# A change to a kernel

A Trainium2 kernel in raw Bass. Each change is traced through the code before it is run; then its result is given, and at the end why.

## The inputs

From the reference program:

~~~python
D_MODEL = 1024
BATCH = 1
SEQ = 256
DEPTH = 2
HEAD_DIM = 64
LRU_WIDTH = D_MODEL // 2
LRU_BLOCKS = LRU_WIDTH // HEAD_DIM
SB_HEADS = D_MODEL // 256
FOX_HEADS = D_MODEL // 256
SB_WIDTH = SB_HEADS * HEAD_DIM
FOX_WIDTH = FOX_HEADS * HEAD_DIM
D_MIX = LRU_WIDTH + SB_WIDTH + FOX_WIDTH
CONV_WIDTH = 4
LRU_C = 8.0
D_FF = 2816
Q_BLOCK = 128
N_SUB = 3
EPS = 1e-6
SPLIT_SIZES = (LRU_WIDTH, LRU_WIDTH,
               SB_WIDTH, SB_WIDTH, SB_WIDTH,
               FOX_WIDTH, FOX_WIDTH, FOX_WIDTH,
               FOX_HEADS)
N_IN = sum(SPLIT_SIZES)
SPLIT_POINTS = tuple(int(v) for v in np.cumsum(SPLIT_SIZES)[:-1])
CHUNK = 64
NEG_INF = -1e30
N_MIXERS = 4
GROUP_W = D_MODEL // N_MIXERS
D_MIX_2 = N_MIXERS * GROUP_W
POOL_WINDOWS = (2, 4, 8, 16)
N_POOL_GROUPS = len(POOL_WINDOWS)
POOL_GROUP = GROUP_W // N_POOL_GROUPS
CA_HEADS = GROUP_W // HEAD_DIM
CA_LEFT_CHUNKS = 8
CA_MAX_REL = 256
CA_REL_SIZE = CHUNK + CA_MAX_REL
SA_HEADS = GROUP_W // HEAD_DIM
def setup_inputs(seed=0):
    out = dict(first_inputs(seed))
    for name, value in second_inputs(seed + 1).items():
        if name != "x":
            out[name + "_2"] = value
    return out
def setup_inputs(seed=0):
    import zlib
    import numpy as np
    out = dict(_drawn_inputs(seed))
    spreads = {}
    factors = {'b_rgate': 8.0,
     'b_igate': 8.0,
     'g_mix_2': 3.311,
     'pool_scale_2': 4.66,
     'ca_rel_2': 2.877,
     'mla_g_cq_2': 8.0,
     'mla_g_ckv_2': 7.61,
     'g_group_2': 4.321,
     'g_ffn_2': 4.576}
    for name, (base, spread) in spreads.items():
        noise = np.random.default_rng([zlib.crc32(name.encode()), seed]).standard_normal(out[name].shape)
        drawn = base * np.exp(spread * noise) if base else spread * noise
        out[name] = jnp.asarray(drawn.astype(out[name].dtype))
    for name, factor in factors.items():
        out[name] = (out[name] * factor).astype(out[name].dtype)
    return out
~~~

## The kernel

This version passes the check below. Parts that the changes do not touch are left out, as marked.

~~~python
from contextlib import ExitStack
import numpy as np
import concourse.bass as bass
from concourse import mybir
F32 = mybir.dt.float32
F32R = mybir.dt.float32r
ALU = mybir.AluOpType
ACT = mybir.ActivationFunctionType
AX = mybir.AxisListType
D = 1024
S = 256
KD = 8
NF = 22
EPS = 1e-6
# ... lines 15 to 22 left out
def columns(spec):
    at, out = 0, {}
    for name, n in spec:
        out[name] = at
        at += n
    return out, at
CONST_SPEC = [("bd", 128), ("ntri", 128), ("partner", 96), ("rev", 128), ("cos", 256), ("sin", 256),
              ("cnt", 512), ("causal", 128), ("nones", 128), ("chunk", 256), ("sbpos", 128), ("sb01", 128),
              ("ident", 128), ("ones", 128), ("eps", 1), ("one", 1)]
CONST, NCONST = columns(CONST_SPEC)
FIRST = CONST["ident"]
VEC_SPEC = [("gfinal", 8), ("lam", 8), ("c", 8)]
for _l in range(2):
    VEC_SPEC += [(f"bada{_l}", 72), (f"gnorm{_l}", 24), (f"convw{_l}", 16), (f"convb{_l}", 4), (f"br{_l}", 4),
                 (f"bi{_l}", 4), (f"gmix{_l}", 8), (f"gqk{_l}", 2), (f"bf{_l}", 1),
                 (f"bmod{_l}", 48), (f"g2mix{_l}", 8), (f"gcq{_l}", 2), (f"gckv{_l}", 1),
                 (f"ggroup{_l}", 8), (f"gffn{_l}", 8), (f"wf{_l}", 32)]
VEC, NVEC = columns(VEC_SPEC)
SUBS = [("ffn", 0, 0), ("mix1", 0, 1), ("ffn", 0, 2), ("ffn", 1, 0), ("mix1", 1, 1), ("ffn", 1, 2),
        ("mix2", 0, 0), ("ffn", 0, 1), ("mix2", 1, 0), ("ffn", 1, 1)]
NSUB = len(SUBS)
# ... lines 44 to 47 left out
FFN_AT = {n: j for j, n in enumerate(n for n in range(NSUB) if SUBS[n][0] == "ffn")}
# ... lines 49 to 58 left out
def ada_halves(n, t):
    halves = range(2 * ADA_N[n])
    ticks = NF - 3 if n == NSUB - 1 else NTICK["ffn"] - 3
    return [half_panel(n, q) for q in halves if 3 + q * ticks // len(halves) == t]
def build(nc, A):
    ctx = ExitStack()
    with ctx:
# ... lines 66 to 69 left out
        PS = ctx.enter_context(nc.psum_tensor("PS", [128, 8, 512], F32))
# ... lines 71 to 79 left out
        SQ = sb("SQ", [128, KD, S])
# ... lines 81 to 84 left out
        VC = sb("VC", [128, NVEC])
        MOD = sb("MOD", [128, 240])
        AB = sb("AB", [128, 88])
        SM_ = sb("SMALL", [128, 188])
# ... lines 89 to 101 left out
        s_astep, s_dstep = sem("s_astep"), sem("s_dstep")
        s_xr, s_xg, s_xgl, s_fss, s_frs, s_fa, s_fd = (sem("s_" + k) for k in ("xr", "xg", "xgl", "fss", "frs", "fa", "fd"))
        s_cc, s_shift, s_row, s_flip = (sem("s_" + k) for k in ("cc", "shift", "row", "flip"))
        s_xt, s_x0, s_sq, s_ss, s_r = sem("s_xt"), sem("s_x0"), sem("s_sq"), sem("s_ss"), sem("s_r")
        s_xn, s_hh, s_hl = sem("s_xn"), sem("s_hh"), sem("s_hl")
        s_ab, s_yh, s_yl, s_psum, s_free, s_early = (sem("s_" + k) for k in ("ab", "yh", "yl", "psum", "free", "early"))
# ... lines 108 to 113 left out
        s_asc, s_amx, s_aex = sem("s_asc"), sem("s_amx"), sem("s_aex")
        s_atr, s_apt, s_apv = sem("s_atr"), sem("s_apt"), sem("s_apv")
# ... lines 116 to 130 left out
        def const(name, n=None, rows=128):
            n = n or dict(CONST_SPEC)[name]
            return CN[0:rows, CONST[name]:CONST[name] + n]
        def vec(name, i=0, n=1):
            return VC[:, VEC[name] + i:VEC[name] + i + n]
        ident, ones, bd, ntri, partner, rev, causal, nones = (const(n) for n in (
            "ident", "ones", "bd", "ntri", "partner", "rev", "causal", "nones"))
        eps = const("eps")
        ident1 = identr[:, :].bitcast(F32)
        one = const("one")
# ... lines 141 to 254 left out
        stat = [SM_[:, 32 + 16 * i:48 + 16 * i] for i in range(4)]
        spl = SM_[:, 96:112]
        rs0, rs1 = SM_[:, 0:2], SM_[:, 2:4]
# ... lines 258 to 310 left out
        def _(e):
# ... lines 312 to 317 left out
            for p, (kind, i, j) in enumerate(loads):
# ... lines 319 to 332 left out
                if kind == "ada":
                    name, k = ada_source(i)
                    e.dma_start(ring[:, p % NSLOT, :], A[name][k][:, D * j:D * j + D]).then_inc(s_slot[p % NSLOT], 16)
# ... lines 336 to 350 left out
        def _(e):
# ... lines 352 to 357 left out
            for buf in (FQ, FK, LX[:, :, 0:3]):
                e.memset(buf, 0.0).then_inc(s_zero1, 1)
            e.wait_ge(s_zero1, 2)
# ... lines 361 to 367 stand in the diff
                    e.tensor_tensor(SQ[:, c, :], SQ[:, c - 1, :], SQ[:, c, :], ALU.add).then_inc(s_psum, 1)
            def softplus():
                z, x, s_, q_, p_ = SM_[:, 128:136], SM_[:, 136:144], SM_[:, 164:172], SM_[:, 172:180], SM_[:, 180:188]
                count = 0
                def step(ins):
                    nonlocal count
                    count += 1
                    ins.then_inc(s_pstep, 1)
                    e.wait_ge(s_pstep, count)
                def ts(out, a, c1, c2, op0, op1=None):
                    return e.tensor_scalar(out, a, c1, c2, op0) if op1 is None else e.tensor_scalar(out, a, c1, c2, op0, op1)
# ... lines 379 to 382 left out
                step(ts(p_, q_, 1.0 / 15, 1.0 / 13, ALU.mult, ALU.add))
                for m in (11, 9, 7, 5, 3, 1):
                    step(e.tensor_tensor(p_, p_, q_, ALU.mult))
                    step(ts(p_, p_, 1.0 / m, None, ALU.add))
                step(e.tensor_tensor(p_, p_, s_, ALU.mult))
                step(ts(p_, p_, 2.0, None, ALU.mult))
                step(e.tensor_tensor(p_, p_, z, ALU.add))
                for l in range(2):
                    ts(spl[:, 8 * l:8 * l + 4], p_[:, 4 * l:4 * l + 4], 8.0, None, ALU.mult)
                    ts(spl[:, 8 * l + 4:8 * l + 8], p_[:, 4 * l:4 * l + 4], -8.0, None, ALU.mult)
                    last = ts(SM_[:, 156 + l:157 + l], vec(f"gqk{l}"), 0.125, None, ALU.mult)
# ... lines 394 to 400 left out
                def step(ins):
                    nonlocal count
                    count += 1
                    ins.then_inc(s_pwide, 1)
                    e.wait_ge(s_pwide, count)
# ... lines 406 to 426 left out
            for n, (kind, l, _) in enumerate(SUBS):
# ... lines 428 to 444 left out
                if n == 5:
                    e.wait_ge(s_zero2, 8)
# ... lines 447 to 454 stand in the diff
                return e.matmul(out, lhsT, rhs, start=start, stop=stop, skip_group_check=skip)
            def narrow(out, moving):
# ... lines 457 to 486 left out
            def sum_squares(m):
                e.wait_ge(s_psum, 7 * m)
                if m > 1:
                    e.wait_ge(s_r, m - 1)
                mm(PS[:, 6, 0:256], ones, SQ[:, KD - 1, :]).then_inc(s_ss, 1)
# ... lines 492 to 592 left out
            def turned_back(c):
                e.wait_ge(*((s_xg, c + 1) if c < KD - 1 else (s_xgl, 1)))
                for t in range(2):
                    last = e.transpose(PS[:, (6 if c < 4 else 0) + t, 128 * (c % 4):128 * (c % 4) + 128], XG[:, c, 128 * t:128 * t + 128], ident1)
# ... lines 597 to 607 stand in the diff
                for i in range(KD * kt):
                    c, k, g = i // kt, i % kt, i % 8
                    h = h0 + i // 8
# ... lines 611 to 624 left out
                        last.then_inc(s_half, 1)
                    elif k == kt - 1:
                        last.then_inc(s_op, 1)
# ... lines 628 to 638 stand in the diff
                for f in range(NF):
                    if f >= 5:
                        e.wait_ge(s_glu, NF * j + f - 4)
# ... lines 642 to 648 left out
            def mixer1(n):
                l = SUBS[n][1]
                a0, r0, p0, o0 = ATT0[n], TR0[n], PROJ0[n], OUT0[n]
# ... lines 652 to 687 left out
                def fox_turn(t):
                    e.wait_ge(s_aex, a0 + t + 1)
                    for kt in range(t + 1):
                        r = t + kt
                        if r == 2:
                            e.wait_ge(s_apt, r0 + 1)
# ... lines 694 to 696 left out
                def fox_values():
                    e.wait_ge(s_apt, r0 + 3)
                    e.wait_ge(s_proj, p0 + 9)
                    e.wait_ge(s_gnr, l + 1)
                    for t in range(2):
# ... lines 702 to 705 left out
                        last.then_inc(s_apv, 1)
                def stick_scores(p):
# ... lines 708 to 711 left out
                    for j in range(2):
                        rows = slice(64 * j, 64 * j + 64)
                        mm(PS[:, 2 + 2 * p + j, 256:384], SBK[rows, p, 128:256], SBQ[rows, p, 128:256],
                           start=False, stop=False, skip=True).then_inc(s_z, 1)
# ... lines 716 to 734 left out
                def recurrence_sums():
                    e.wait_ge(s_apt, r0 + 2)
# ... lines 737 to 777 left out
            def mixer2(n):
                l = SUBS[n][1]
                h0 = 2 * UNIT0[n]
                a0, r0, p0, o0 = ATT0[n], TR0[n], PROJ0[n], OUT0[n]
# ... lines 782 to 827 left out
                def latent_sums():
                    e.wait_ge(s_msq, l + 1)
                    for t in range(2):
                        for k in range(2):
                            mm(PS[:, 6, 256 + t:257 + t], MSQ[:, k, 128 * t:128 * t + 128], one, start=k == 0, stop=k == 1)
                    mm(PS[:, 6, 0:256], ones, MSQ[:, 2, :]).then_inc(s_mss, 1)
# ... lines 834 to 841 left out
                        last = mm(PS[:, 7, 256 * j:256 * j + 256], CKV[:, 128 * j:128 * j + 128], wv)
                    last.then_inc(s_mv, 1)
                def scores_free(a):
# ... lines 845 to 853 stand in the diff
                    for kt in range(t + 1):
                        last = mm(s4[:, h // 2, h % 2, 128 * kt:128 * kt + 128],
                                  table[kt][:, h, 128 * (t - kt):128 * (t - kt) + 128], rev, start=False, stop=kt == t, skip=True)
                    return last
                def sa_score(a, t):
                    m = 128 * (t + 1)
                    scores_free(a)
                    e.wait_ge(s_sel, 2 * l + t + 1)
                    s4 = score_pair(2, t)
                    for j in range(2):
                        mm(s4[:, :, j, :], identr[:, :], WKR[t][:, :].rearrange("p (o k) -> p o k", o=1).to_broadcast([128, 2, m]),
                           start=True, stop=False, skip=True)
                    for h in range(4):
                        rows = slice(64 * (h % 2), 64 * (h % 2) + 64)
                        mm(s4[:, h // 2, h % 2, :], SAQ[rows, h // 2, 128 * t:128 * t + 128], SAK[rows, 0:m], start=False, stop=False, skip=True)
# ... lines 869 to 871 left out
                def ca_score(a, t):
                    scores_free(a)
                    s4 = score_pair(2, t)
                    for h in range(4):
                        rows = slice(64 * (h % 2), 64 * (h % 2) + 64)
                        mm(s4[:, h // 2, h % 2, :], CAQ[rows, h // 2, 128 * t:128 * t + 128], CAK[rows, h // 2, 0:128 * (t + 1)],
                           start=h < 2, stop=False, skip=True)
                    for h in range(4):
                        last = toe(s4, t, h, TCA)
                    last.then_inc(s_asc, 1)
                def turn(a, t, r):
                    e.wait_ge(s_aex, a + 1)
                    for kt in range(t + 1):
                        if r + kt >= r0 + 2:
                            e.wait_ge(s_apt, r + kt - 1)
                        for h in range(4):
# ... lines 888 to 902 stand in the diff
                    e.wait_ge(s_pmixg, l + 1)
                    e.wait_ge(s_o, o)
                    for j in range(2):
# ... lines 906 to 911 left out
                def of_sa(kt, h):
# ... lines 913 to 935 left out
                def beside_caq():
                    mla_score(a0 + 1, 1)
                    e.wait_ge(s_relu, 6 * (l + 1))
                    turn(a0, 0, r0)
                def beside_cav():
                    turn(a0 + 1, 1, r0 + 1)
# ... lines 942 to 944 left out
                def beside_cak():
# ... lines 946 to 948 left out
                    attend(a0 + 2, 0, r0 + 4, o0 + 4, of_sa)
                    turned_out(n, o0 + 2)
                columns(n, 7, 1, 6, beside_caq)
                attend(a0, 0, r0 + 1, o0, of_mla)
                tokens(n, 8, 0, 7, beside_cav)
                attend(a0 + 1, 1, r0 + 3, o0 + 2, of_mla)
                turned_out(n, o0)
                turn(a0 + 2, 0, r0 + 3)
                columns(n, 9, 1, 8, beside_cak)
                turned_out(n, o0 + 3)
                turn(a0 + 3, 1, r0 + 4)
# ... lines 960 to 966 stand in the diff
                    5: (lambda: turned_out(n, o0 + 6),),
                    6: (lambda: turned_out(n, o0 + 7),),
# ... lines 969 to 972 left out
            for k in range(KD):
                last = e.transpose(PS[:, k // 4, 128 * (k % 4):128 * (k % 4) + 128], vec("c", k).to_broadcast([128, 128]), ident)
            last.then_inc(s_cspread, 1)
            e.wait_ge(s_xload, 16)
            def turned_in(rows, c, b):
                for t in range(2):
                    q = 256 * (c % 2) + 128 * t
                    last = e.transpose(PS[:, b, q:q + 128], rows[:, t, 128 * c:128 * c + 128], ident)
# ... lines 981 to 1013 left out
        def _(e):
            count = {"step": 0, "half": 0}
            def step(ins):
                count["step"] += 1
                ins.then_inc(s_astep, 1)
                e.wait_ge(s_astep, count["step"])
            def lnexp():
                e.preload_act_table_set(LNEXP)
            def hi_half(i):
# ... lines 1023 to 1029 left out
                e.activation(half_of(i)[0], slot_of(("half", i, 0))[:, 0:w], ACT.Copy).then_inc(s_hi, 1)
# ... lines 1031 to 1033 left out
            def gained(m, c):
# ... lines 1035 to 1039 left out
                e.activation(HH[:, c, 0:S], X[:, c, :], ACT.Copy, scale=AB[:, 8 * m + c:8 * m + c + 1]).then_inc(s_yh, 1)
            def square(m, c):
                e.activation(SQ[:, c, :], X[:, c, :], ACT.Square).then_inc(s_sq, 1)
            def norm(m):
# ... lines 1044 to 1046 left out
                e.activation(R[:, :], R[:, :], ACT.Exp, scale=-0.5).then_inc(s_r, 1)
# ... lines 1048 to 1056 left out
            def renewed(n, c):
# ... lines 1058 to 1068 left out
                if n + 1 == NSUB and c < KD - 1:
                    e.activation(XG[:, c, :], X[:, c, :], ACT.Copy, scale=vec("gfinal", c)).then_inc(s_xg, 1)
# ... lines 1071 to 1076 left out
            def ffn(n):
                j = FFN_AT[n]
                def rounded(f):
                    e.wait_ge(s_glu, NF * j + f + 1)
                    e.activation(AH[:, f, :], G6[:, 3 + f % 3, :], ACT.Copy).then_inc(s_ah, 1)
# ... lines 1082 to 1090 left out
                for f in range(2 if n > 0 else 0, NF):
# ... lines 1092 to 1099 left out
                    if n == 0 and f == 16:
                        e.wait_ge(s_const_rest, 16)
                        for exact, k in ((identr, "ident"), (causalr, "causal"), (sbposr, "sbpos")):
                            e.activation(exact[:, :], const(k), ACT.Copy).then_inc(s_exact, 1)
# ... lines 1104 to 1119 left out
            def tile_scale(n, o):
                ss, rs = SM_[:, 112 + o % 2:113 + o % 2], SM_[:, 114 + o % 2:115 + o % 2]
                e.wait_ge(s_o, o + 1)
                step(e.activation(JK, OT[o % 4], ACT.Square, accum_out=ss))
                step(e.activation(ss, ss, ACT.Ln, bias=eps, scale=1.0 / 256))
                e.activation(rs, ss, ACT.Exp, scale=-0.5).then_inc(s_oss, 1)
            def tile_out(n, o):
                at, t = OTILES[SUBS[n][0]][o - OUT0[n]]
                e.wait_ge(s_ot, o + 1)
                for c in range(2):
                    last = e.activation(YH[:, at + c, 128 * t:128 * t + 128], PS[:, turn_bank(n, o), 256 + 128 * c:384 + 128 * c], ACT.Copy,
                                        scale=vec(gains_of(n), at + c))
                last.then_inc(s_oh, 1)
            def mixer1(n):
                l = SUBS[n][1]
                u0, h0 = UNIT0[n], 2 * UNIT0[n]
                a0, r0, p0, o0 = ATT0[n], TR0[n], PROJ0[n], OUT0[n]
                def projected(u, out, b, scale=1.0):
                    e.wait_ge(s_half, h0 + 2 * u + 2)
                    e.activation(out, pair(b), ACT.Copy, scale=scale).then_inc(s_proj, 1)
                def gate_out(i):
                    e.wait_ge(s_gate, 4 * l + i + 1)
                    for g in range(2):
                        bias = VEC[f"br{l}"] + 4 * g + i
                        last = e.activation(G[:, i, g, :], PS[:, 2 + i, 256 * g:256 * g + 256], ACT.Sigmoid,
                                            bias=VC[:, bias:bias + 1], scale=1.0)
                    last.then_inc(s_sig, 1)
                def stick_logs(p):
# ... lines 1148 to 1151 left out
                    e.activation(l_, l_, ACT.Ln, bias=one, scale=1.0).then_inc(s_zl, 1)
                def stick_weights(p):
                    e.wait_ge(s_cum, 2 * l + p + 1)
                    e.activation(SBL[p], PS[:, 2 + 2 * p:4 + 2 * p, 0:384], ACT.Exp).then_inc(s_ze, 1)
                def exponents(t):
                    p3, s3, st = softmax_of(t), score_bank(n, (2, 4)[t], t), stat[t]
# ... lines 1158 to 1162 left out
                def by_keys(r):
                    e.wait_ge(s_atr, r0 + r + 1)
                    e.activation(PT[:, r, :], PS[:, 6 + r % 2, :], ACT.Copy).then_inc(s_apt, 1)
# ... lines 1166 to 1199 left out
                e.activation(F1, F1, ACT.Ln, bias=one[0:4, :], scale=1.0).then_inc(s_fln, 1)
# ... lines 1201 to 1207 left out
                e.activation(TT, TT, ACT.Exp, scale=0.5).then_inc(s_mult, 1)
                e.wait_ge(s_fxss, l + 1)
                for b in range(2):
                    half = sq[:, 2 * b:2 * b + 2, :]
                    step(e.activation(half, pair(6 + b), ACT.Ln, bias=eps, scale=1.0 / 64))
                    e.activation(half, half, ACT.Exp, scale=-0.5).then_inc(s_fxr, 1)
# ... lines 1214 to 1217 left out
                e.activation(SBK, pair(1), ACT.Copy).then_inc(s_proj, 1)
# ... lines 1219 to 1229 left out
                e.activation(GT[:, 0, :], GT[:, 0, :], ACT.Exp, scale=-0.5).then_inc(s_gnr, 1)
                by_keys(2)
                stick_logs(1)
                for k in range(4):
                    e.wait_ge(s_gny, 4 * l + k + 1)
                    e.activation(YH[:, k, :], LG[:, k, :], ACT.Copy).then_inc(s_gnh, 1)
# ... lines 1236 to 1256 left out
            def mixer2(n):
                l = SUBS[n][1]
                u0, h0 = UNIT0[n], 2 * UNIT0[n]
                a0, r0, p0, o0 = ATT0[n], TR0[n], PROJ0[n], OUT0[n]
                def landed_in(u):
                    e.wait_ge(s_half, h0 + 2 * u + 2)
                def projected(u, out, b, scale=1.0):
                    landed_in(u)
                    e.activation(out, pair(b), ACT.Copy, scale=scale).then_inc(s_proj, 1)
# ... lines 1266 to 1276 left out
                def exponents2(a, t, scale, turns):
                    p3, s3, s4, st = softmax2_of(a, t), score_bank(n, 2, t), score_pair(2, t), stat[a % 2]
# ... lines 1279 to 1286 left out
                def by_keys(r, kt, tiles):
                    e.wait_ge(s_atr, r + 1)
                    e.wait_ge(s_apv, tiles)
                    e.activation(PT2[:, kt, :], PS[:, 4 + r % 2, :], ACT.Copy).then_inc(s_apt, 1)
# ... lines 1291 to 1303 left out
                e.activation(SAK[64:128, :], PS[0:64, 0, 0:256], ACT.Copy).then_inc(s_proj, 1)
# ... lines 1305 to 1313 left out
                e.activation(IW, v3(PS[:, 7, 0:256], 2)[:, :, 64:72], ACT.Copy, scale=float(8 ** -0.5 * 64 ** -0.5)).then_inc(s_sav, 1)
# ... lines 1315 to 1317 left out
                e.activation(CKV, PS[:, 0, 0:256], ACT.Copy).then_inc(s_proj, 1)
# ... lines 1319 to 1326 left out
                step(e.activation(MSQ[:, 3, :], PS[:, 6, 0:256], ACT.Ln, bias=eps, scale=1.0 / 128))
                e.activation(rq, rq, ACT.Exp, scale=-0.5).then_inc(s_rq, 1)
                e.activation(MSQ[:, 3, :], MSQ[:, 3, :], ACT.Exp, scale=-0.5).then_inc(s_mr, 1)
# ... lines 1330 to 1333 left out
                e.activation(MV, pair(7), ACT.Copy).then_inc(s_mkv, 1)
                projected(6, PU[:, :, 16:272], 0)
                exponents2(a0, 0, rq[:, 0:1], r0)
                hi(u0 + 8)
                by_keys(r0, 0, a0)
                exponents2(a0 + 1, 1, rq[:, 1:2], r0)
                projected(7, CAQ, 1, 0.125)
                hi(u0 + 9)
                tile_scale(n, o0)
                by_keys(r0 + 1, 0, a0 + 1)
                by_keys(r0 + 2, 1, a0 + 1)
                tile_scale(n, o0 + 1)
                exponents2(a0 + 2, 0, 1.0, r0 + 1)
                projected(8, CAV, 0)
                hi_half(2 * u0 + 20)
                tile_out(n, o0)
                by_keys(r0 + 3, 0, a0 + 2)
                tile_scale(n, o0 + 2)
                hi_half(2 * u0 + 21)
                tile_out(n, o0 + 1)
# ... lines 1354 to 1361 stand in the diff
                by_keys(r0 + 5, 1, a0 + 3)
# ... lines 1363 to 1375 stand in the diff
                hi_half(2 * u0 + 25)
                tile_out(n, o0 + 6)
                tile_out(n, o0 + 7)
# ... lines 1379 to 1389 left out
            e.activation(CB[:, :], PS[:, 0:2, :].rearrange("p a s -> p (a s)"), ACT.Copy).then_inc(s_cb, 1)
            e.wait_ge(s_lam, 1)
            e.activation(SM_[:, 136:144], SM_[:, 128:136], ACT.Exp, scale=-1.0).then_inc(s_lame, 1)
            e.wait_ge(s_const, 16)
            e.wait_ge(s_xload, 16)
            for t in range(2):
                step(e.activation(xr_rows[:, t, :], x_rows[:, t, :], ACT.Square, accum_out=rs0[:, t:t + 1]))
            step(e.activation(rs0, rs0, ACT.Ln, bias=eps, scale=1.0 / D))
            step(e.activation(rs0, rs0, ACT.Exp, scale=-0.5))
            for t in range(2):
                e.activation(xr_rows[:, t, :], x_rows[:, t, :], ACT.Copy, scale=rs0[:, t:t + 1]).then_inc(s_xr, 1)
            def input_columns(b):
                e.wait_ge(s_xt, b + 1)
                e.activation(X[:, 2 * b:2 * b + 2, :], pair(2 + b % 2), ACT.Copy).then_inc(s_x0, 1)
            def scaled(c):
                e.wait_ge(s_xt, 4 + c // 2 + 1)
                xr = PS[:, 4 + c // 2, 256 * (c % 2):256 * (c % 2) + 256]
                e.activation(SQ[:, c, :], xr, ACT.Copy, scale=AB[:, c:c + 1]).then_inc(s_xn, 1)
            def rounded_in(c):
                e.wait_ge(s_xn, c + 1)
                e.wait_ge(s_mod, 4 + c // 2 + 1)
                e.activation(HH[:, c, 0:S], SQ[:, c, :], ACT.Identity, bias=MOD[:, c:c + 1], scale=1.0).then_inc(s_hh, 1)
# ... lines 1412 to 1419 left out
            e.activation(shift_out, PS[0:1, 0, 0:256], ACT.Copy).then_inc(s_row, 1)
# ... lines 1421 to 1425 left out
            for i in range(2):
                e.activation(WFH[:, i, :], vec(f"wf{i}", 0, 32), ACT.Copy).then_inc(s_wfa, 1)
            hi_half(1)
            for n, (kind, l, _) in enumerate(SUBS):
# ... lines 1430 to 1433 left out
                elif kind == "mix2":
                    mixer2(n)
                else:
                    ffn(n)
                if n + 1 < NSUB:
# ... lines 1439 to 1446 stand in the diff
        @block.vector
        def _(e):
            count = {"step": 0}
            def step(ins):
                count["step"] += 1
                ins.then_inc(s_dstep, 1)
                e.wait_ge(s_dstep, count["step"])
            def ts(out, a, s1, s2, op0, op1):
                return e.tensor_scalar(out, a, s1, s2, op0) if s2 is None else e.tensor_scalar(out, a, s1, s2, op0, op1)
# ... lines 1456 to 1459 left out
            def lo_half(i):
                u = i // 2
                if u >= len(units):
                    return
                w = units[u][1]
                wh, wl = half_of(i)
                e.wait_ge(s_hi, i + 1)
                tt(wl, slot_of(("half", i, 0))[:, 0:w], wh.bitcast(F32), ALU.subtract).then_inc(s_lo, 1)
            def lo(u):
                lo_half(2 * u)
                lo_half(2 * u + 1)
            def ada_half(i, j):
# ... lines 1472 to 1474 left out
                bias = vec(f"bada{i // 36}", 2 * (i % 36) + j) if i < 72 else vec(f"bmod{(i - 72) // 24}", 2 * ((i - 72) % 24) + j)
# ... lines 1476 to 1482 left out
            def share(n, q):
# ... lines 1484 to 1488 left out
            def gains(m):
                g = vec(f"gnorm{m // 3}", 8 * (m % 3), 8) if m < 6 else vec((f"g2mix{(m - 6) // 2}", f"gffn{(m - 6) // 2}")[m % 2], 0, 8)
                e.wait_ge(s_mod, 12 * m + 8 if m > 0 else 4)
                stt(AB[:, 8 * m:8 * m + 8], MOD[:, 24 * m + 8:24 * m + 16], 1.0, g, ALU.add, ALU.mult).then_inc(s_ab, 1)
            def norm(m):
                e.wait_ge(s_r, m)
                for c in range(KD):
                    gain = AB[:, 8 * m + c:8 * m + c + 1]
                    stt(SQ[:, c, :], X[:, c, :], gain, R[:, :], ALU.mult, ALU.mult).then_inc(s_xn, 1)
# ... lines 1498 to 1526 left out
            def residual(n, c):
                e.wait_ge(*summed(n, c))
                stt(X[:, c, :], PS[:, down_bank(n, c), 0:256], MOD[:, 24 * n + 16 + c:24 * n + 17 + c], X[:, c, :], ALU.mult,
                    ALU.add).then_inc(s_x, 1)
            def down(n):
# ... lines 1532 to 1534 left out
                for t in range(first, NTICK[kind]):
                    if t > NF:
                        lo(UNIT0[n] + t + 1)
                    for c in ends_in(n, t - first):
                        residual(n, c)
                        if n == NSUB - 1 and c == KD - 1:
                            e.wait_ge(s_x, 8 * NSUB)
                            ts(XG[:, c, :], X[:, c, :], vec("gfinal", c), None, ALU.mult, None).then_inc(s_xgl, 1)
# ... lines 1543 to 1575 left out
            def unit_rows(n, o):
                e.wait_ge(s_oss, o + 1)
                ts(OT[o % 4], OT[o % 4], SM_[:, 114 + o % 2:115 + o % 2], None, ALU.mult, None).then_inc(s_od, 1)
            def tile_rest(n, o):
                at, t = OTILES[SUBS[n][0]][o - OUT0[n]]
                q = slice(128 * t, 128 * t + 128)
                e.wait_ge(s_oh, o + 1)
                for c in range(2):
                    last = stt(YL[:, at + c, q], PS[:, turn_bank(n, o), 256 + 128 * c:384 + 128 * c], vec(gains_of(n), at + c),
                               YH[:, at + c, q].bitcast(F32), ALU.mult, ALU.subtract)
                last.then_inc(s_ol, 1)
            def partial(n, c):
                e.wait_ge(*summed2(n, 0, c))
                stt(X[:, c, :], out_bank2(n, 0, c), MOD[:, 24 * n + 16 + c:24 * n + 17 + c], X[:, c, :], ALU.mult,
                    ALU.add).then_inc(s_xp, 1)
            def renewal(n):
# ... lines 1592 to 1594 left out
                for c in range(KD):
                    e.wait_ge(*summed2(n, 1, c))
                    stt(X[:, c, :], out_bank2(n, 1, c), MOD[:, 24 * n + 16 + c:24 * n + 17 + c], X[:, c, :], ALU.mult,
                        ALU.add).then_inc(s_x, 1)
# ... lines 1599 to 1607 left out
            def mixer1(n):
                l = SUBS[n][1]
                u0 = UNIT0[n]
                a0, r0, p0, o0 = ATT0[n], TR0[n], PROJ0[n], OUT0[n]
                cw, cbv = VEC[f"convw{l}"], VEC[f"convb{l}"]
                F0, F1 = FT[0:4, 0, :], FT[0:4, 1, :]
                def conv(i):
# ... lines 1615 to 1620 left out
                    stt(U[:, i, :], LX[:, i, 0:256], VC[:, cw + i:cw + i + 1], U[:, i, :], ALU.mult, ALU.add).then_inc(s_u, 1)
# ... lines 1622 to 1629 left out
                def maxima(t):
                    e.wait_ge(s_asc, a0 + t + 1)
                    e.tensor_reduce(stat[t][:, 0:4], score_bank(n, (2, 4)[t], t), AX.X, ALU.max, negate=True).then_inc(s_amx, 1)
                def fox_tile(t):
                    st = stat[t]
                    e.wait_ge(s_aex, a0 + t + 1)
                    step(e.reciprocal(st[:, 12:16], st[:, 8:12]))
                    e.wait_ge(s_apv, a0 + t + 1)
                    tt(v3(OT[t], 4), v3(PS[:, 6 + t, 0:256], 4),
                       st[:, 12:16].rearrange("p (h o) -> p h o", o=1).to_broadcast([128, 4, 64]), ALU.mult).then_inc(s_o, 1)
# ... lines 1640 to 1678 left out
                stt(TT, q, 1.0, TT, ALU.add, ALU.mult).then_inc(s_om, 1)
# ... lines 1680 to 1685 left out
                ts(FQ[96:100, :, :], every, 1.0, None, ALU.mult, None).then_inc(s_F, 1)
# ... lines 1687 to 1739 left out
            def mixer2(n):
                l = SUBS[n][1]
                u0 = UNIT0[n]
                a0, r0, p0, o0 = ATT0[n], TR0[n], PROJ0[n], OUT0[n]
# ... lines 1744 to 1764 left out
                def selected(t):
# ... lines 1766 to 1768 left out
                    ts(WKR[t][:, :], wk, BIG, -BIG, ALU.mult, ALU.add).then_inc(s_sel, 1)
                def key_turn():
# ... lines 1771 to 1776 left out
                    tt(KH[64:96, :, :], k1.rearrange("p (o s) -> p o s", o=1).to_broadcast([32, 4, 256]),
                       k2.rearrange("p (o s) -> p o s", o=1).to_broadcast([32, 4, 256]), ALU.add).then_inc(s_qkr, 1)
                def query_turn():
                    cos, sin = const("cos"), const("sin")
# ... lines 1781 to 1784 left out
                    for h in range(4):
                        a = 32 * h
                        last = tt(QH[64:96, h, :], ROT[a:a + 32, 0:256], ROT[a:a + 32, 256:512], ALU.add)
# ... lines 1788 to 1791 left out
                def maxima2(a, t, scaled=False):
                    st = stat[a % 2]
                    e.wait_ge(s_asc, a + 1)
                    if scaled:
                        ins = e.tensor_reduce(st[:, 0:4], score_bank(n, 2, t), AX.X, ALU.max, negate=True)
                    else:
                        ins = e.tensor_reduce(v3(st[:, 0:4], 2), score_pair(2, t), AX.X, ALU.max, negate=True)
                    if scaled:
                        step(ins)
                        e.wait_ge(s_rq, l + 1)
                        ins = ts(st[:, 4:8], st[:, 0:4], rq[:, t:t + 1], None, ALU.mult, None)
                    ins.then_inc(s_amx, 1)
# ... lines 1804 to 1813 stand in the diff
                       st[:, 12:16].rearrange("p (h o) -> p h o", o=1).to_broadcast([128, 4, 64]), ALU.mult).then_inc(s_o, 1)
                def pooled(t, o):
                    e.wait_ge(s_poolmm, 2 * l + t + 1)
                    tile_free(o)
                    tt(OT[o % 4], PS[:, 6, 0:256], PSR, ALU.mult).then_inc(s_o, 1)
                def narrow_pools():
                    cnt = v3(const("cnt"), 2)
# ... lines 1821 to 1824 left out
                    step(tt(PW[:, 0, 1:272], PU[:, 0, 1:272], PU[:, 0, 0:271], ALU.add))
                    tt(U2[0:64, 0, :], PW[0:64, 0, 16:272], cnt[0:64, 0, :], ALU.mult)
                    step(tt(P2[:, 0, 3:272], PW[:, 0, 3:272], PW[:, 0, 1:270], ALU.add))
                    step(tt(U2[64:128, 0, :], P2[64:128, 0, 16:272], cnt[64:128, 0, :], ALU.mult))
                    tt(U2[:, 0, :], U2[:, 0, :], PU[:, 0, 16:272], ALU.subtract).then_inc(s_pmix, 1)
                ts(SM_[:, 120:122], vec(f"gcq{l}", 0, 2), float(96 ** -0.5), None, ALU.mult, None).then_inc(s_gcq, 1)
                lo(u0 + 1)
                norm(n)
                lo_half(2 * u0 + 4)
                normalised(n)
                lo_half(2 * u0 + 5)
# ... lines 1836 to 1846 left out
                lo_half(2 * u0 + 12)
                latent_norm()
                lo_half(2 * u0 + 13)
# ... lines 1850 to 1858 left out
                largest(1, (0,))
                attended2(a0, o0)
                largest(1, (1, 2, 3))
# ... lines 1862 to 1868 stand in the diff
                attended2(a0 + 1, o0 + 2)
                tile_rest(n, o0)
                largest(1, (6, 7))
# ... lines 1872 to 1903 stand in the diff
                partial(n, 4)
                tile_rest(n, o0 + 5)
                unit_rows(n, o0 + 7)
                partial(n, 5)
                lo_half(2 * u0 + 25)
                tile_rest(n, o0 + 6)
                partial(n, 6)
                tile_rest(n, o0 + 7)
                partial(n, 7)
# ... lines 1913 to 1920 left out
            step(ts(SM_[:, 164:172], SM_[:, 136:144], 2.0, None, ALU.add, None))
            ts(SM_[:, 128:136], vec("lam", 0, 8), -1.0, 0.0, ALU.mult, ALU.max)
# ... lines 1923 to 1935 left out
            tt(MOD[:, 4:6], PS[:, 1, 0:2], vec("bada0", 4, 2), ALU.add).then_inc(s_mod, 1)
# ... lines 1937 to 1939 left out
            lo_half(0)
            for k in range(4, KD):
                h_rest(0, k)
            lo_half(1)
            for n, (kind, l, _) in enumerate(SUBS):
                if n == 1:
                    e.wait_ge(s_const_rest, 16)
                if kind == "mix1":
                    mixer1(n)
                elif kind == "mix2":
                    mixer2(n)
                else:
                    ffn(n)
            e.wait_ge(s_frs, 1)
            for g in range(2):
                e.wait_ge(s_xt, 8 + g + 1)
                ts(OUT[:, 1, 512 * g:512 * g + 512], PS[:, (7, 1)[g], :], rs1[:, 1:2], None, ALU.mult, None).then_inc(s_fd, 1)
def constants():
    c = np.zeros((128, NCONST), np.float32)
    def put(name, a):
        a = np.asarray(a, np.float32)
        c[0:a.shape[0], CONST[name]:CONST[name] + a.shape[1]] = a
    i = np.arange(128)
    put("ident", np.eye(128))
    put("ones", np.ones((128, 128)))
    put("bd", (i[:, None] // 64 == i[None, :] // 64))
    put("ntri", np.where(i[:, None] >= i[None, :], -1.0, 0.0))
    put("nones", -np.ones((128, 128)))
    put("rev", (i[:, None] // 64 * 64 + 63 - i[:, None] % 64 == i[None, :]))
    p = np.zeros((128, 96))
    p[96 + (np.arange(32) + 16) % 32, 64 + np.arange(32)] = 1.0
    put("partner", p)
# ... lines 1972 to 1974 left out
    put("cos", cos[:, i % 16].T)
    put("sin", (sin[:, i % 16] * np.where(i % 32 < 16, -1.0, 1.0)[None, :]).T)
# ... lines 1977 to 1979 left out
    put("cnt", cnt.reshape(2, 128, 256).transpose(1, 0, 2).reshape(128, 512))
    put("causal", np.where(i[None, :] <= i[:, None], 0.0, -BIG))
    chunk = np.zeros((128, 256))
    chunk[:, 128:] = np.where(i[None, :] // 64 <= i[:, None] // 64, 0.0, -BIG)
    put("chunk", chunk)
    put("sbpos", np.where(i[:, None] >= i[None, :], -BIG, 0.0))
    put("sb01", (i[:, None] < i[None, :]))
    put("eps", np.full((128, 1), EPS))
    put("one", np.ones((128, 1)))
    return c
def buckets():
    rel = -(np.arange(320) - 63)
    n = np.abs(rel)
    nf = np.maximum(n, 1).astype(np.float32)
# ... lines 1994 to 2107 left out
~~~

## The check

Each version is built for the chip and then run in the instruction-level simulator with its race detector on. The run must end, and the outputs must be finite and agree with the reference within bounds. A version can fail by a data race, a semaphore race, a deadlock, NaN or inf, wrong values, a read of memory that it has not written, or a refusal by the build. The simulator fills memory that was never written with NaN and refuses most reads of bytes that still belong to an earlier tile.

## Change 1, to the kernel above

~~~diff
--- before.py
+++ after.py
@@ -361,7 +361,7 @@
             for rows in (FQ[64:68, :, :], FK[96:100, :, :]):
                 e.dma_start(rows.rearrange("p a s -> p (a s)"), A["onehead"]).then_inc(s_fsel, 16)
             def square_sums(m):
-                for c in range(1, KD):
+                for c in range(1, KD if m < NSUB else KD - 1):
                     e.wait_ge(s_sq, 8 * m - 7 + c)
                     if c > 1:
                         e.wait_ge(s_psum, 7 * m + c - 8)
@@ -447,8 +447,7 @@
                     for i, buf in enumerate((QH, KH)):
                         e.dma_start(buf[96:99, :, :].rearrange("p a s -> p (a s)"), A["mlamask"][i]).then_inc(s_mlamask, 16)
                     toeplitz(TSA, A["t5rel"], s_toe_sa)
-                if n + 1 < NSUB:
-                    square_sums(n + 1)
+                square_sums(n + 1)
         @block.tensor
         def _(e):
             def mm(out, lhsT, rhs, start=True, stop=True, skip=False):
@@ -597,11 +596,10 @@
                 if c % 4 == 3:
                     last.then_inc(s_xt, 1)
             def token_sums(c):
-                e.wait_ge(s_sq, 8 * NSUB - 8 + c + 1)
                 for t in range(2):
-                    last = mm(PS[:, 2, t:t + 1], SQ[:, c, 128 * t:128 * t + 128], one, start=c == 0 and t == 0, stop=c == KD - 1, skip=True)
-                if c == KD - 1:
-                    last.then_inc(s_fss, 1)
+                    last = mm(PS[:, 2, t:t + 1], SQ[:, c, 128 * t:128 * t + 128], one, start=c < KD - 1 and t == 0,
+                              stop=c == KD - 1, skip=True)
+                return last
             def out_proj(n, xh, xl, ready):
                 kt = depth_of(n)
                 h0 = down_half(n)
@@ -628,11 +626,12 @@
                     if n == NSUB - 1 and k == kt - 1:
                         if c >= 2:
                             turned_back(c - 2)
-                            token_sums(c - 2)
                 if n == NSUB - 1:
+                    e.wait_ge(s_psum, 7 * NSUB - 1)
+                    token_sums(6)
                     turned_back(6)
-                    token_sums(6)
-                    token_sums(7)
+                    e.wait_ge(s_sq, 8 * NSUB)
+                    token_sums(7).then_inc(s_fss, 1)
                     turned_back(7)
             def ffn(n):
                 j = FFN_AT[n]
@@ -845,9 +844,10 @@
                     if a > a0:
                         e.wait_ge(s_aex, a)
                 def mla_score(a, t):
-                    scores_free(a)
                     s3 = score_bank(n, 2, t)
-                    for h in range(4):
+                    for h in (0, 1, 2, 3) if t == 0 else (2, 3, 0, 1):
+                        if h == 0:
+                            scores_free(a)
                         last = mm(s3[:, h, :], QH[:, h, 128 * t:128 * t + 128], KH[:, h, 0:128 * (t + 1)])
                     last.then_inc(s_asc, 1)
                 def toe(s4, t, h, table):
@@ -888,15 +888,16 @@
                             last = e.transpose(PS[:, 4 + (r + kt) % 2, 128 * h:128 * h + 128],
                                                softmax2_of(a, t)[:, h, 128 * kt:128 * kt + 128], ident1)
                         last.then_inc(s_atr, 1)
-                def attend(a, t, r, o, of):
+                def attend(a, t, r, o, of, heads=range(4)):
                     e.wait_ge(s_apt, r)
                     if o > o0:
                         e.wait_ge(s_o, o)
-                    for h in range(4):
+                    for h in heads:
                         for kt in range(t + 1):
                             last = mm(PS[:, 6, 64 * h:64 * h + 64], PT2[:, kt, 128 * h:128 * h + 128], of(kt, h),
                                       start=kt == 0, stop=kt == t)
-                    last.then_inc(s_apv, 1)
+                    if 3 in heads:
+                        last.then_inc(s_apv, 1)
                 def pooled(t, o):
                     e.wait_ge(s_poolw, 32 * (l + 1))
                     e.wait_ge(s_pmix, l + 1)
@@ -960,7 +961,8 @@
                 e.wait_ge(s_proj, p0 + 9)
                 out_round(n, 0, {
                     0: (lambda: e.wait_ge(s_toe_ca, 64 * (l + 1)), lambda: e.wait_ge(s_proj, p0 + 10), lambda: ca_score(a0 + 4, 0)),
-                    1: (lambda: attend(a0 + 3, 1, r0 + 6, o0 + 5, of_sa), lambda: ca_score(a0 + 5, 1), lambda: turn(a0 + 4, 0, r0 + 6)),
+                    1: (lambda: attend(a0 + 3, 1, r0 + 6, o0 + 5, of_sa, (0, 1)), lambda: ca_score(a0 + 5, 1),
+                        lambda: attend(a0 + 3, 1, r0 + 6, o0 + 5, of_sa, (2, 3)), lambda: turn(a0 + 4, 0, r0 + 6)),
                     2: (lambda: attend(a0 + 4, 0, r0 + 7, o0 + 6, of_ca), lambda: turned_out(n, o0 + 4), lambda: turn(a0 + 5, 1, r0 + 7)),
                     3: (lambda: attend(a0 + 5, 1, r0 + 9, o0 + 7, of_ca),),
                     4: (lambda: turned_out(n, o0 + 5),),
@@ -1354,8 +1356,8 @@
                 tile_scale(n, o0 + 3)
                 tile_out(n, o0 + 2)
                 exponents2(a0 + 3, 1, 1.0, r0 + 3)
+                tile_out(n, o0 + 3)
                 tile_scale(n, o0 + 4)
-                tile_out(n, o0 + 3)
                 e.wait_ge(s_wsum, 2 * l + 2)
                 projected(9, CAK, 1)
                 by_keys(r0 + 4, 0, a0 + 3)
@@ -1363,13 +1365,13 @@
                 hi_half(2 * u0 + 22)
                 exponents2(a0 + 4, 0, 1.0, r0 + 4)
                 hi_half(2 * u0 + 23)
-                tile_scale(n, o0 + 5)
                 by_keys(r0 + 6, 0, a0 + 4)
                 exponents2(a0 + 5, 1, 1.0, r0 + 6)
-                tile_scale(n, o0 + 6)
+                tile_scale(n, o0 + 5)
                 tile_out(n, o0 + 4)
                 by_keys(r0 + 7, 0, a0 + 5)
                 by_keys(r0 + 8, 1, a0 + 5)
+                tile_scale(n, o0 + 6)
                 hi_half(2 * u0 + 24)
                 tile_scale(n, o0 + 7)
                 tile_out(n, o0 + 5)
@@ -1439,8 +1441,8 @@
                     norm(n + 1)
             e.wait_ge(s_fss, 1)
             step(e.activation(rs1, PS[:, 2, 0:2], ACT.Ln, bias=eps, scale=1.0 / D))
-            step(e.activation(rs1, rs1, ACT.Exp, scale=-0.5))
-            e.activation(rs0, rs1, ACT.Copy).then_inc(s_frs, 1)
+            e.activation(rs1, rs1, ACT.Exp, scale=-0.5).then_inc(s_frs, 1)
+            e.wait_ge(s_frs, 1)
             for g in range(2):
                 e.wait_ge(s_xt, 8 + g + 1)
                 e.activation(OUT[:, 0, 512 * g:512 * g + 512], PS[:, (6, 0)[g], :], ACT.Copy, scale=rs1[:, 0:1]).then_inc(s_fa, 1)
@@ -1804,10 +1806,15 @@
                 def tile_free(o):
                     if o >= o0 + 4:
                         e.wait_ge(s_ot, o - 3)
-                def attended2(a, o):
+                def inverses(a):
                     st = stat[a % 2]
                     e.wait_ge(s_aex, a + 1)
                     step(e.reciprocal(st[:, 12:16], st[:, 8:12]))
+                def attended2(a, o):
+                    inverses(a)
+                    values_out(a, o)
+                def values_out(a, o):
+                    st = stat[a % 2]
                     e.wait_ge(s_apv, a + 1)
                     tile_free(o)
                     tt(v3(OT[o % 4], 4), v3(PS[:, 6, 0:256], 4),
@@ -1862,7 +1869,6 @@
                 pooled(0, o0 + 1)
                 lo_half(2 * u0 + 18)
                 maxima2(a0 + 2, 0)
-                lo_half(2 * u0 + 19)
                 unit_rows(n, o0)
                 unit_rows(n, o0 + 1)
                 largest(1, (4, 5))
@@ -1872,32 +1878,34 @@
                 selected(1)
                 pooled(1, o0 + 3)
                 unit_rows(n, o0 + 2)
-                lo_half(2 * u0 + 20)
+                lo_half(2 * u0 + 19)
                 tile_rest(n, o0 + 1)
                 unit_rows(n, o0 + 3)
+                lo_half(2 * u0 + 20)
                 maxima2(a0 + 3, 1)
                 attended2(a0 + 2, o0 + 4)
                 tile_rest(n, o0 + 2)
                 lo_half(2 * u0 + 21)
+                tile_rest(n, o0 + 3)
                 unit_rows(n, o0 + 4)
                 gates(n)
                 share(n, 0)
-                tile_rest(n, o0 + 3)
                 lo_half(2 * u0 + 22)
                 maxima2(a0 + 4, 0)
                 partial(n, 0)
                 share(n, 1)
                 lo_half(2 * u0 + 23)
-                attended2(a0 + 3, o0 + 5)
+                inverses(a0 + 3)
                 partial(n, 1)
                 maxima2(a0 + 5, 1)
-                unit_rows(n, o0 + 5)
+                values_out(a0 + 3, o0 + 5)
                 attended2(a0 + 4, o0 + 6)
                 partial(n, 2)
+                unit_rows(n, o0 + 5)
+                tile_rest(n, o0 + 4)
                 share(n, 2)
-                tile_rest(n, o0 + 4)
+                partial(n, 3)
                 unit_rows(n, o0 + 6)
-                partial(n, 3)
                 share(n, 3)
                 attended2(a0 + 5, o0 + 7)
                 lo_half(2 * u0 + 24)
~~~

### Trace

1. Hunks in order.
 - GpSimd `square_sums`: for m = NSUB (10) it now runs c = 1..6. It touches SQ, `s_sq` and `s_psum`.
 - The GpSimd loop calls `square_sums(n + 1)` for the last n too.
 - PE `token_sums`: the `s_sq` wait goes, start/stop change and it returns `last`. Bank 2, columns 0:2.
 - PE tail of the last down projection: `s_psum` and `s_sq` waits, with only `token_sums(6)` and `token_sums(7)`.
 - `mla_score`: for t = 1 the heads run 2,3,0,1 and `scores_free` comes at h = 0. Banks 2, 3.
 - `attend` takes a head list; `s_apv` rises only with head 3. Bank 6.
 - `out_round` entry 1: `attend` split around `ca_score(a0 + 5, 1)`.
 - ACT mixer2: `tile_scale`/`tile_out` order changes for tiles 3 to 6.
 - ACT tail: rs1 Exp raises `s_frs`; the rs0 copy is dropped.
 - DVE: `attended2` is split into `inverses` and `values_out`.
 - DVE: `lo_half` 19 and 20, `tile_rest`, `unit_rows` and `partial` are moved.

2. `square_sums(10)`. At c = 1, `e.wait_ge(s_sq, 8 * m - 7 + c)` is 74, so squares 0 and 1 of the tenth norm are done (72 came before). At c = 2 it waits 75 and `s_psum` 64, which is 63 + 1. At c = 6 it waits 79 and 68. Six increments give 69. PE waits `7 * NSUB - 1` = 69. The counts agree, and each add is chained by its own semaphore wait. SQ[:,6] then holds squares 0..6.

3. Do the flags keep both columns of bank 2? c = 6, t = 0 has start: `c < KD - 1 and t == 0`. It clears the bank's bits and writes column 0. t = 1 has no start and finds its bit clear, so it overwrites, as the Trainium skill's PSUM page states. c = 7 has no start and adds to both columns. `turned_back(6)` in between writes banks 0 and 1, not 2. SQ[:,7] is untouched by GpSimd and is guarded by `s_sq` 80. `s_fss` sits on the last matmul, and matmuls complete in program order. Closed.

4. Did the dropped `s_sq` waits protect anything else? They ordered later PE work after squares. `turned_back(4)` goes to banks 0/1 after `s_xg` 5, an ACT product of X chunk 4 and so after residual 4, a later point than square 3. Its bank guard is not weakened. Bank 2 is now first written at a later point than before, after squares 0..6. No cycle: squares depend on residuals, whose matmuls are all issued before the new `s_psum` wait.

5. ACT tail. Ln is stepped, Exp raises `s_frs`, and ACT waits on it before using rs1[:,0:1]. DVE waits `s_frs` 1 and already reads `rs1[:, 1:2]`. The printed tail has no reader of rs0. Closed by `e.wait_ge(s_frs, 1)`.

6. `mla_score(a0 + 1, 1)`. Four heads of 256 fp32 fill banks 2 and 3, so heads 2,3 are in bank 3. Score a0 with t = 0 is 4 × 128 = 512 columns: bank 2 only. So maxima and exponents of a0 never read bank 3, and `scores_free` still precedes heads 0,1. `s_asc` rises on head 1, the last issued, after both banks. Does an earlier reader of bank 3 remain, such as an indexer relu? `e.wait_ge(s_relu, 6 * (l + 1))` still follows this call. The lines that read those scores and name their banks are left out. This stays an open, possible race; nothing printed shows one.

7. Split `attend(a0 + 3)`. Head groups are opened and closed one at a time, so clearing bits between heads loses nothing. `ca_score(a0 + 5, 1)` writes banks 2,3. The second call repeats satisfied waits. PT2 is next overwritten by `by_keys(r0 + 6, 0, a0 + 4)`, which waits `s_apv` a0 + 4, raised only by the (2, 3) call. Closed. Entry 1 has four callables where others have three; `out_round` is left out, but its tuples already vary from one to three.

8. stat reuse. (a0 + 3) % 2 equals (a0 + 5) % 2. DVE does `inverses(a0 + 3)`, stepped, reading 8:12 and writing 12:16. Then `maxima2(a0 + 5, 1)` writes 0:4 and releases ACT, which puts new sums into 8:12. `values_out(a0 + 3)` reads 12:16, next written by `inverses(a0 + 5)`, later on DVE. Closed by the order of `inverses` before `maxima2`.

9. `tile_scale` slots are o % 2 of SM_ 114:116. ACT may overwrite rs for o once `s_o` is o + 1, so `unit_rows(o - 2)` must precede the producer of o on DVE. New order: rows 3 before `values_out` of 5; rows 4 before `attended2` of 6; rows 5 before `attended2(a0 + 5, o0 + 7)`. Earlier tiles: rows 0, 1 before producers 2, 3; rows 2 before 4. All hold.

10. OT reuse: `tile_free(o)` waits `s_ot` o - 3, and still stands inside `values_out` and `pooled`. Closed.

11. Deadlock around lo 19. `columns(n, 9, ...)` needs lo 18, 19. DVE reaches lo 19 after `pooled(1, o0 + 3)` and `unit_rows(o0 + 2)`. The latter needs ACT `tile_scale(o0 + 2)`, after `by_keys(r0 + 3)`, whose `turn(a0 + 2)` stands before columns 9 on PE. Pool matmul 1 is in a left-out part of PE code, and whether it precedes the second half of unit 9 cannot be read. `beside_cak` contains `attend(a0 + 2, 0, r0 + 4, o0 + 4, of_sa)`, which waits `s_o` o0 + 4, that is, pooled tile 3; so the pool matmul precedes that attend, inside or before the beside block. A small risk remains.

12. Tile 3. DVE `tile_rest(o0 + 3)` needs ACT `tile_out(o0 + 3)`, after `exponents2(a0 + 3)`, fed by the earlier `maxima2(a0 + 3, 1)`, and PE `turned_out(n, o0 + 3)`, after unit 9. lo 19, `unit_rows(o0 + 3)` and `tile_rest(o0 + 2)` all precede it on DVE. Then `tile_scale(o0 + 4)` feeds `unit_rows(o0 + 4)`. No cycle.

13. Output round. `maxima2(a0 + 5)` needs `ca_score(a0 + 5)`, which needs `s_aex` a0 + 5, fed by `maxima2(a0 + 4)`. `partial(1)` needs nothing from `values_out(a0 + 3)`. `attend(a0 + 4)` waits `s_o` o0 + 6, given by `values_out`, before DVE waits for `s_apv` a0 + 5. ACT `tile_scale(o0 + 5)` comes after `exponents2(a0 + 5)`, and DVE asks for it only after `attended2(a0 + 4)` and `partial(2)`. PE `turn(a0 + 5)` needs only that exponent.

14. End of the round. `tile_rest(o0 + 4)` needs `tile_out(o0 + 4)`, whose transpose is entry 2. `partial(3)` may need `attend(a0 + 5)`, hence `by_keys` r0 + 8 and `s_o` o0 + 7; ACT reaches these before `tile_scale(o0 + 6)`, and DVE asks for tile 6 only afterwards. `unit_rows(o0 + 6)` before `attended2(a0 + 5)` is then served. `lo_half(24)` has `hi_half(24)` after `tile_scale(o0 + 6)`, which waits for nothing later. No cycle.

15. Weighing. Counts, slots and queue orders close in the printed lines. The riskiest new access is the bank 3 write before `scores_free`; its a0 part closes by `s3 = score_bank(n, 2, t)`, 512 columns at t = 0, while older users of bank 3 lie in left-out lines. Second is the delayed lo 19. Forecast: the version passes, with a data race as the main alternative.

Verdict before the run: it passes the check (chance of passing: 76 in 100).

### Result

The version passed the check. It also gave the right result on a Trainium2 chip.

## Why change 1 passed

A near version failed with a data race:

~~~text
RaceCondition: Single-core race (core 0)
WRITE(SMALL) without proper synchronization with prior op READ(SMALL) which is DVE instruction #1302, but this WRITE is only synchronized with DVE instructions through #1301.
Prior Instruction I-22670 : DVE Reciprocal wait:S[s_aex]>=8 out=[dt.float32@SMALL_set+60:[[188, 128], [1, 4]]] in=[dt.float32@SMALL_set+56:[[188, 128], [1, 4]]]  update:S[s_dstep]++1
Current Instruction I-19236 : ACT Activation wait:S[s_atr]>=12 out=[dt.float32@SCR_set+5120:[[22248, 128], [1, 256]], dt.float32@SMALL_set+56:[[188, 128], [1, 1]]] in=[dt.float32@PS_set+1024:[[4096, 128], [1, 256]], dt.float32@SMALL_set+48:[[188, 128], [1, 1]], 1, 0] func=ActivationFunctionType.Exp 
~~~

From that version to this one (the hunks that bear on the fault; 5 others are left out):

~~~diff
--- before.py
+++ after.py
@@ -1804,8 +1807,13 @@
                     if o >= o0 + 4:
                         e.wait_ge(s_ot, o - 3)
-                def attended2(a, o):
+                def inverses(a):
                     st = stat[a % 2]
                     e.wait_ge(s_aex, a + 1)
                     step(e.reciprocal(st[:, 12:16], st[:, 8:12]))
+                def attended2(a, o):
+                    inverses(a)
+                    values_out(a, o)
+                def values_out(a, o):
+                    st = stat[a % 2]
                     e.wait_ge(s_apv, a + 1)
                     tile_free(o)
@@ -1888,7 +1896,8 @@
                 share(n, 1)
                 lo_half(2 * u0 + 23)
+                inverses(a0 + 3)
                 partial(n, 1)
                 maxima2(a0 + 5, 1)
-                attended2(a0 + 3, o0 + 5)
+                values_out(a0 + 3, o0 + 5)
                 attended2(a0 + 4, o0 + 6)
                 partial(n, 2)
~~~

The place most easily broken is the softmax statistics slot. `st = stat[a % 2]` gives a0 + 3 and a0 + 5 the same columns, and `maxima2(a0 + 5, 1)` now stands before the values of a0 + 3 are scaled. Once that maximum raises `s_amx`, ACT can run the exponents of a0 + 5, whose accumulated sums land in `st[:, 8:12]`.

In the near version the whole `attended2(a0 + 3, o0 + 5)` came after the maximum, so its reciprocal still had to read the old sums. The message names this pair: a DVE Reciprocal reading SMALL+56 (48 + 8, `stat[1]` columns 8:12) and writing SMALL+60, against an ACT Exp whose accumulator output goes to SMALL+56. ACT was synchronised with DVE only through #1301, while the reciprocal is #1302.

Here `inverses(a0 + 3)` stands before `partial(n, 1)` and `maxima2(a0 + 5, 1)`. Its reciprocal is inside `step`, so DVE waits for its completion before the maximum is issued. `values_out` then needs only `st[:, 12:16]`, rewritten only by the later `inverses(a0 + 5)`. The rule comes from the message and the code: the last read of the columns that a slot's next writer will overwrite must be ordered before the increment that lets that writer start.

The trace in hindsight. Step 8 decided it, naming the slot, the columns and the order that the near version lacked. Step 13 is false in "needs only that exponent": `turn(a0 + 5, 1, r0 + 7)` also waits `s_apt` for r0 + 6 and r0 + 7, both met by `by_keys` calls that ACT issues before the exponents of a0 + 5. Step 14 is false in "ACT reaches these": `s_o` at o0 + 7 is raised by DVE in `attended2(a0 + 4, o0 + 6)`. Step 1 is false in "start/stop change": in `token_sums` only the `start` expression changes, and `stop=c == KD - 1` stays. None of these slips changes the verdict. Steps 6, 7, 11, 13 and 14 leaned on left-out lines. The pass settles, for the simulator, the doubts over bank 3's earlier readers and over a deadlock from the delayed `lo_half(2 * u0 + 19)`; the chip run gave the right result.

To carry over. When a reduction that releases another engine is moved ahead of work on an older tile in the same slot, check that the older tile's last read of the columns that engine will overwrite has completed before the releasing increment.
